# A change to a kernel

A Trainium2 kernel in raw Bass. Each change is traced through the code before it is run; then its result is given, and at the end why.

## The inputs

From the reference program:

~~~python
D_MODEL = 2048
BATCH = 1
SEQ = 512
DEPTH = 1
MIX_W = D_MODEL
ATT_W = MIX_W // 2
HEAD_DIM = 128
N_ATT_HEADS = ATT_W // HEAD_DIM
CONV_W = MIX_W // 4
CONV_TAPS = 3
POOL_W = MIX_W - ATT_W - CONV_W
POOL_WINDOWS = (2, 4, 8, 16)
POOL_GROUP = POOL_W // len(POOL_WINDOWS)
Q_BLOCK = 128
LN_EPS = 1e-5
DEEPNORM_ALPHA = (2 * DEPTH) ** 0.25
DEEPNORM_BETA = (8 * DEPTH) ** -0.25
IN_WIDTHS = (ATT_W, ATT_W, ATT_W, ATT_W, N_ATT_HEADS,
             CONV_W, CONV_W, CONV_W, CONV_W, POOL_W, POOL_W)
IN_W = sum(IN_WIDTHS)
IN_SPLITS = tuple(sum(IN_WIDTHS[:i + 1]) for i in range(len(IN_WIDTHS) - 1))
CHUNK = 64
D_MIX = D_MODEL
ATTN_WIDTH = D_MIX // 2
SSD_WIDTH = D_MIX - ATTN_WIDTH
ATTN_HEAD_DIM = 128
ATTN_Q_HEADS = ATTN_WIDTH // ATTN_HEAD_DIM
ATTN_KV_HEADS = 2
ROPE_THETA = 500000.0
ROPE_PARTIAL_DIV = 4
IDX_HEADS = 16
IDX_HEAD_DIM = 64
IDX_TOPK_MAX = 256
SSD_HEAD_DIM = 64
SSD_HEADS = SSD_WIDTH // SSD_HEAD_DIM
SSD_GROUPS = 4
SSD_STATE = 128
SSD_CONV = 4
def setup_inputs(seed=0):
    out = dict(first_inputs(seed))
    for name, value in second_inputs(seed + 1).items():
        if name != "x":
            out[name + "_2"] = value
    return out
def setup_inputs(seed=0):
    import zlib
    import numpy as np
    out = dict(_drawn_inputs(seed))
    spreads = {}
    factors = {'pool_scale': 4.027, 'conv_b_2': 8.0, 'd_skip_2': 2.692, 'ln_b_2': 5.569}
    for name, (base, spread) in spreads.items():
        noise = np.random.default_rng([zlib.crc32(name.encode()), seed]).standard_normal(out[name].shape)
        drawn = base * np.exp(spread * noise) if base else spread * noise
        out[name] = __import__('jax').numpy.asarray(drawn.astype(out[name].dtype))
    for name, factor in factors.items():
        out[name] = (out[name] * factor).astype(out[name].dtype)
    return out
~~~

## The kernel

This version passes the check below. Parts that the changes do not touch are left out, as marked.

~~~python
from contextlib import ExitStack, contextmanager
import concourse.bass as bass
from concourse import mybir
import numpy as np
P = 128
S = 512
D = 2048
QB = S // P
KT = D // P
UNIT = 1024
UK = UNIT // P
HEADS = 8
SSD_HEADS = 16
# ... lines 14 to 17 left out
ALPHA = 2.0 ** 0.25
# ... lines 19 to 26 left out
T_MISC = T_BACK1 + 28
T_SSD = T_MISC + 1
# ... lines 29 to 34 left out
HALF = D // 2
NORM_CUTS = [(0, 1024, D)] * (QB - 1) + [(0, 1024, 1536, D)]
STORED = [16 * QB, 16 * QB + 16 * (2 * QB + 1)]
# ... lines 38 to 41 left out
HALVES = [(of, pair) for of in SEVEN for pair in range(2)]
# ... lines 43 to 49 left out
FIRST_OF = {"C21": "S3", "C22": "S3", "C12": "S2", "C11": "A11"}
LAST_OF = {"C21": "A11", "C22": "S1", "C11": "A12", "C12": "S4"}
SUMMED = ["S3 0:4", "S3 4:8", "S2 0:4", "S2 4:7", "S2 7:8", "S1 0:4", "S1 4:8", "S4 0:4", "S4 4:8"]
CUT = ["S3 0:4", "S3 4:8", "S2 0:4", "S2 4:7", "S2 7:8", "S1 0:4", "S1 4:8", "S4 0:4", "S4 4:8"]
# ... lines 54 to 60 stand in the diff
X_CUTS = [(0, 1), (1, 2)] + [(k, k + 2) for k in range(2, KT, 2)]
PC = {}
NPAR = 0
for _name, _n in (("b_f", 1), ("conv_w", 12), ("pool_scale", 4), ("conv_w2", 64), ("conv_b2", 16),
# ... lines 65 to 90 left out
def block_kernel(nc, x_t, x_rows, w_fg, stream, params, pool_w, ln1, ln2, rope_idx, rope_qk, out):
    fp32, fp32r = mybir.dt.float32, mybir.dt.float32r
    ACT, ALU, AX = mybir.ActivationFunctionType, mybir.AluOpType, mybir.AxisListType.X
    MULT, ADD, SUB, MIN, MAX = ALU.mult, ALU.add, ALU.subtract, ALU.min, ALU.max
    h_rows = nc.dram_tensor("h_rows", [S, D], fp32, kind="Internal").ap()
# ... lines 96 to 99 left out
    with ExitStack() as ctx:
# ... lines 101 to 107 left out
        feats = sb("feats", [P, KT, S])
        raw_at = nc.sbuf_base
        raw = sb("raw", [P, 4, UNIT])
# ... lines 111 to 126 left out
        bias = sb("bias", [P, QB, S])
        probs = sb("probs", [P, QB, S])
# ... lines 129 to 132 left out
        wide = sb("wide", [P, D])
# ... lines 134 to 162 left out
        pair_units = [[t[:, 2 * i:2 * i + 2, :].rearrange("p a b -> p (a b)") for t in (bias, probs) for i in range(2)],
                      [probsT[:, 2 * i:2 * i + 2, :].rearrange("p a b -> p (a b)") for i in range(2)]
                      + [wide[:, UNIT * i:UNIT * i + UNIT] for i in range(2)]]
# ... lines 166 to 192 left out
        last_buf = feats[:, 14:16, :].rearrange("p a b -> p (a b)")[:, S - 16:2 * S]
        gamma = probsT[:, :, :].rearrange("p a b -> p (a b)")
        beta = wide[:, :]
        xdt = wide[:, 0:1024].rearrange("p (c f) -> p c f", c=QB)
        states = wide[:, 1024:2048].rearrange("p (c f) -> p c f", c=QB)
        resid = [bias, probs]
# ... lines 199 to 206 left out
        def row(r):
            return feats[:, 4 * r:4 * r + 4, :].rearrange("p a b -> p (a b)")
        def half_row(r, i):
            return row(r)[:, HALF * i:HALF * i + HALF]
# ... lines 211 to 226 left out
        HALF_SETS = [B[0:2], B[2:4], [ACC[1], ACC[0]], [O, M]]
        SET_OF = [0, 1, 2, 3, 0, 1, 2, 3, 0, 1, 2, 3, 2, 3]
        TURNED = [B, B, B, [O, M, B[0], B[1]]]
# ... lines 230 to 236 left out
        hi_ready, lo_ready, unit_used = sem("hi_ready"), sem("lo_ready"), sem("unit_used")
# ... lines 238 to 261 left out
        split_ready = sem("split_ready")
        pool_in, pool_done = sem("pool_in"), sem("pool_done")
        resid_loaded = [sem("resid_loaded0"), sem("resid_loaded1")]
        ln_loaded, resid_made = sem("ln_loaded"), sem("resid_made")
# ... lines 266 to 269 left out
        rows_turned, rows_stored = sem("rows_turned"), sem("rows_stored")
        rest_scaled, act_scaled, bank_scaled = sem("rest_scaled"), sem("act_scaled"), sem("bank_scaled")
        ln1_loaded = sem("ln1_loaded")
# ... lines 273 to 292 left out
        def _(sp):
# ... lines 294 to 296 left out
            def load_x(c):
                k0, k1 = X_CUTS[c]
                sp.dma_start(feats[:, k0:k1, :], x_t[:, k0:k1, :]).then_inc(x_loaded[c], 16)
# ... lines 300 to 330 left out
            def load_back(tile, u):
# ... lines 332 to 342 left out
                of, pair = HALVES[n // 4]
# ... lines 344 to 357 left out
            def store_round(unit, k, t):
                sp.wait_ge(second_made, t + 1)
                for i, of in enumerate(("S2", "S1", "A22", "S3")):
                    sp.dma_start(sums2_dram[at(MADE_UNITS[of] + unit), :, S * k:S * k + S].rearrange("u p n -> p (u n)"),
                                 wide[:, S * i:S * i + S]).then_inc(second_stored, 16)
# ... lines 363 to 368 left out
            def load_back2(tile, u):
                m, s = tile // 2, 2 * (tile % 2) + u
                n = 2 * (tile - T_BACK2) + u
                if n - 4 in SPLIT2:
                    sp.wait_ge(split_ready, len(SPLIT) + SPLIT2.index(n - 4) + 1)
                sp.wait_ge(lo_ready, 4 * m + s - 7)
                of, pair = HALVES2[n // 4]
# ... lines 376 to 382 left out
            def load_decay(g, of, bufs):
                for r in range(4):
                    row = SSD_HEADS * of + 4 * g + r
                    sp.dma_start(bufs[r], decay_dram[row:row + 1, :].to_broadcast([P, S])).then_inc(decay_loaded[of][r], 16)
# ... lines 387 to 429 left out
            for r in range(2):
                for i in range(2):
                    sp.wait_ge(rest_normed, 2 * r + i + 1)
                    sp.dma_start(out[P * r:P * r + P, NORM_CUTS[r][i]:NORM_CUTS[r][i + 1]], norm_part(r, i)).then_inc(rows_stored, 16)
            sp.wait_ge(rows_stored, STORED[1])
# ... lines 435 to 486 left out
        def _(pe):
# ... lines 488 to 492 left out
            def project_first():
# ... lines 494 to 514 left out
                last.then_inc(unit_used, 2)
            def project(tile, acc_before, planes_cut=None, after={}):
# ... lines 517 to 519 left out
                for u in range(2):
                    s = 2 * p + u
                    pe.wait_ge(lo_ready, 4 * m + s - 3)
                    for k in range(UK):
# ... lines 524 to 530 left out
                        if k == UK - 1:
                            last.then_inc(unit_used, 1)
                        if e in after:
                            after[e]()
            def project_half(tile, half, acc_before=None, after_unit={}):
# ... lines 536 to 539 left out
                for u in range(2):
# ... lines 541 to 543 left out
                    for k in range(UK):
                        e = u * UK + k
                        if e % 4 == 0:
                            pe.wait_ge(planes_ready, 32 + 4 * (2 * half + 1) + e // 4 + 1)
# ... lines 548 to 551 left out
                    if half == 1:
                        last.then_inc(unit_used, 1)
# ... lines 554 to 604 left out
            warm.then_inc(unit_used, 2)
# ... lines 606 to 662 left out
            def project_sevens(after_unit):
                for h, (of, pair) in enumerate(HALVES):
# ... lines 665 to 673 left out
                    for u in range(4):
# ... lines 675 to 683 left out
                        last.then_inc(unit_used, 1)
# ... lines 685 to 687 left out
                for i in range(2):
                    for n in range(4 * h, 4 * h + 4):
# ... lines 690 to 692 left out
                        if i:
                            last.then_inc(unit_used, 1)
# ... lines 695 to 715 left out
            def wait_unit2(n):
                m, p = tile_at(T_BACK2, n // 2)
                if n in SPLIT2:
                    pe.wait_ge(split_ready, len(SPLIT) + SPLIT2.index(n) + 1)
                else:
                    pe.wait_ge(lo_ready, 4 * m + 2 * p + n % 2 - 3)
            def project_sevens2(after_unit):
                for h, (of, pair) in enumerate(HALVES2):
# ... lines 724 to 732 left out
                    for u in range(4):
# ... lines 734 to 742 left out
                        last.then_inc(unit_used, 1)
# ... lines 744 to 746 left out
                for i in range(2):
                    for n in range(4 * h, 4 * h + 4):
# ... lines 749 to 751 left out
                        if i:
                            last.then_inc(unit_used, 1)
                        elif n == 4 * h + 3:
                            last.then_inc(rows_summed, 1)
            def turn_rows(r, blocks=range(4)):
                pe.wait_ge(rows_scaled, r + 1)
                pe.wait_ge(rest_scaled, r + 1)
                for b in blocks:
# ... lines 760 to 767 left out
                    last.then_inc(rows_turned, 1)
# ... lines 769 to 787 left out
            def idx_scores(t, i):
# ... lines 789 to 798 left out
                for half in range(2):
                    lanes = slice(64 * half, 64 * half + 64)
                    bank = scores_of(t, i, half)
                    if t == NARROW + 1 and bank is M:
                        pe.wait_ge(ssd_exp, EXP_STEPS * (GROUPS - 1) + 5)
                    mm(bank[:, 0:n], QI[t][lanes, P * i:n], k_idx[lanes, 0:n]).then_inc(idx_scored, 1)
# ... lines 805 to 834 left out
            def ssd_heads(g, pair):
                pe.wait_ge(ssd_vec, VEC_STEPS * g + 10 + 2 * pair)
# ... lines 837 to 911 left out
        def _(act):
            step = Steps(act, act_steps)
            def signal(ins, s, value):
                ins.then_inc(s, 1)
                act.wait_ge(s, value)
# ... lines 917 to 919 left out
            def round_unit(m, s, value=None, used=None):
                act.wait_ge(unit_used, 4 * m + s - 3 if used is None else used)
# ... lines 922 to 928 left out
            def take(tile, dst, count, func=ACT.Copy):
                m, p = tile
                act.wait_ge(unit_used, 4 * m + 2 * p + 2)
# ... lines 932 to 936 left out
            def head_exps(a):
                for i in range(QB):
                    n = P * (i + 1)
                    act.wait_ge(logits_ready, 4 * a + i + 1)
                    signal(nc.scalar.activation(probs[:, i, 0:n], probs[:, i, 0:n], ACT.Exp, bias=nmax[:, i:i + 1],
                                                scale=-1.0, accum_out=rowsum[:, i:i + 1]),
                           probs_ready, 4 * a + i + 1)
            def load_cum_row(a):
                act.dma_start(cum_rows, cum_dram[a:a + 1, :].to_broadcast([P, S])).then_inc(cum_loaded, 16)
            def cut_hi(k, value, cols=slice(0, S)):
                signal(nc.scalar.activation(planes_hi[:, k, cols], feats[:, k, cols], ACT.Copy), plane_hi, value)
            def cut_second(start, end):
                for n in range(start, end):
                    signal(nc.scalar.activation(planes_hi[:, n, :], feats[:, SECOND_SLOTS[n], :], ACT.Copy), plane_hi, 48 + n + 1)
            def cut_early(blk, first, after_four=None):
                act.wait_ge(unit_used, 2 * first - 1)
                if blk:
                    act.wait_ge(planes_summed, len(SUMMED) + 1)
                    cut_second(0, EARLY[1])
# ... lines 956 to 961 left out
            act.dma_start(feats[:, 0:1, :], x_t[:, 0:1, :]).then_inc(x_loaded[0], 16)
# ... lines 963 to 993 left out
            signal(nc.scalar.activation(xs, M[0:HEADS, :], ACT.Identity,
                                        bias=par[0:HEADS, PC["b_f"]:PC["b_f"] + 1]), acc_taken, 1)
# ... lines 996 to 1001 left out
            signal(nc.scalar.activation(ls, ls, ACT.Ln, bias=1.0), fg_turn, 2)
# ... lines 1003 to 1058 left out
            def cut_sum(part):
                name, k = part[:2], slice(int(part[3]), int(part[5]))
                if name == "S3":
                    act.wait_ge(pool_in, 3)
                if name == "S1":
                    act.wait_ge(unit_used, 2 * T_BACK1)
                if name == "S4":
# ... lines 1066 to 1071 stand in the diff
                    act.wait_ge(unit_used, 2 * T_BACK2 + (16 if name == "S4" else 24))
                act.wait_ge(planes_summed, len(SUMMED) + max(i for i, c in enumerate(SUMMED2) if c == part or c == name) + 1)
                src = feats[:, k, LEFT] if name == "S4" else feats[:, UK + k.start:UK + k.stop, LEFT if name == "S1" else RIGHT]
                dst = planes_hi[:, k, RIGHT] if name == "S4" else sum_hi[0][:, k, :]
                signal(nc.scalar.activation(dst, src, ACT.Copy), sum_cut, len(CUT) + CUT2.index(part) + 1)
            for n in range(4):
# ... lines 1078 to 1083 left out
                        cut_sum(part)
                t = tile_at(T_POOL, 2 * n + 1)
                if n < 3:
                    turn_round(t)
# ... lines 1088 to 1093 stand in the diff
                    round_unit(m, 2 * p + n % 2)
                def round_range(start, end):
                    for n in range(start, end):
                        round_back(n)
                def load_rows(r0, dst):
                    for r in (r0, r0 + 1):
                        act.dma_start(dst[r - r0], rows_in[P * r:P * r + P, :]).then_inc(resid_loaded[r0 // 2], 16)
                act.wait_ge(unit_used, 2 * first)
                if blk == 0:
# ... lines 1103 to 1111 left out
                    load_rows(0, [t[:, :, :].rearrange("p a b -> p (a b)") for t in resid])
# ... lines 1113 to 1117 left out
                    for n in range(9, 44):
# ... lines 1119 to 1124 left out
                        if n == 20:
                            act.wait_ge(planes_ready, 32)
                            act.wait_ge(planes_summed, len(SUMMED))
                            load_rows(2, [row(2), row(3)])
                        if n == 21:
                            cut_sum("S4 0:4")
                            cut_sum("S4 4:8")
                else:
                    a = 2 * HEADS - 1
                    cut_second(EARLY[1], 8)
# ... lines 1135 to 1140 stand in the diff
                    round_back(8)
                    cut_second(12, 15)
# ... lines 1143 to 1150 stand in the diff
                    cut_sum2("S2 4:8")
                    round_range(15, 21)
                    cut_sum2("S4 0:4")
                    round_back(21)
# ... lines 1155 to 1161 stand in the diff
                    round_back(29)
# ... lines 1163 to 1174 stand in the diff
                    act.wait_ge(var_ready, n)
                    signal(nc.scalar.activation(rstd[:, r, 0:1], mv[:, r, 1:2], ACT.Sqrt, bias=EPS), root_ready, n)
                def scale_rows(r, part):
                    n = 4 * blk + r + 1
                    act.wait_ge(rstd_ready, n)
                    signal(nc.scalar.activation(part, part, ACT.Identity, bias=rstd[:, r, 1:2], scale=rstd[:, r, 0:1]),
                           rows_scaled, n)
                def store_rows(r):
                    for i in range(len(NORM_CUTS[r]) - 1):
                        act.wait_ge(rest_normed, 2 * r + i + 1)
                        act.dma_start(out[P * r:P * r + P, NORM_CUTS[r][i]:NORM_CUTS[r][i + 1]], norm_part(r, i))\
                            .then_inc(rows_stored, 16)
                def cut_turned(r, blocks=range(4)):
                    for b in blocks:
                        n, bank = 4 * r + b + 1, TURNED[r][b]
                        if b < 2:
                            act.wait_ge(rows_turned, n)
                            for k in range(4):
                                cols, e = bank[:, P * k:P * k + P], 4 * b + k
                                ins = nc.scalar.activation(cols, cols, ACT.Identity,
                                                           bias=par[:, PC["ln1_b"] + e:PC["ln1_b"] + e + 1],
                                                           scale=par[:, PC["ln1_g"] + e:PC["ln1_g"] + e + 1])
                            signal(ins, act_scaled, 2 * r + b + 1)
                        else:
                            act.wait_ge(bank_scaled, 2 * r + b - 1)
# ... lines 1200 to 1208 stand in the diff
                    scale_rows(0, half_row(0, 0))
                    root(1)
                    round_back(45)
                    scale_rows(1, half_row(1, 0))
# ... lines 1213 to 1221 left out
                    scale_rows(2, half_row(2, 0))
                    round_back(58)
                    root(3)
                    round_back(59)
# ... lines 1226 to 1233 stand in the diff
                    root(1)
                    round_range(53, 56)
                    root(2)
# ... lines 1237 to 1242 left out
            turn_round(tile_at(T_MISC, 0))
            R = [bias[0:SSD_HEADS, k, :] for k in range(4)]
# ... lines 1245 to 1247 left out
            signal(nc.scalar.activation(R[1], R[1], ACT.Ln, bias=1.0), prep_turn, 2)
# ... lines 1249 to 1259 left out
            def ssd_tile(it, k):
# ... lines 1261 to 1278 left out
                elif k >= 4:
                    if it >= 2:
                        act.wait_ge(feat_done, 16 + 2 * (it - 1))
                    if it == 1:
                        act.wait_ge(rows_stored, STORED[0])
# ... lines 1284 to 1288 left out
            def ssd_root(g):
                act.wait_ge(ssd_mm, squared(g))
                n = EXP_STEPS * g + 5
                signal(nc.scalar.activation(gT[:, :], M[:, :], ACT.Ln, bias=EPS, scale=1.0 / 256), ssd_exp, n)
                signal(nc.scalar.activation(gT[:, :], gT[:, :], ACT.Exp, scale=-0.5), ssd_exp, n + 1)
            def relu_scores(t):
                for i in range(1, QB):
                    for half in range(2):
                        n = 6 * t + 2 * i - 1 + half
# ... lines 1298 to 1303 left out
                        signal(nc.scalar.activation(relu_of(t, i, half)[:, 0:w], scores_of(t, i, half)[:, 0:w], ACT.Relu),
# ... lines 1305 to 1310 left out
                if second is not None:
                    relu_scores(second)
                round_unit(m + 1, 2 * p + 1)
# ... lines 1314 to 1319 stand in the diff
                    if 0 < it < GROUPS and k == 2:
                        for r in range(4):
                            ssd_exps(it - 1, r)
# ... lines 1323 to 1331 left out
            for k, dst in enumerate((kT[:, 0, :], kT[:, 1, :], feats[:, 2, :], feats[:, 3, :])):
# ... lines 1333 to 1378 left out
            back_and_norm(1, T_BACK2, h_rows)
        @block.vector
        def _(dve):
            V = nc.vector
            step = Steps(dve, dve_steps)
            def signal(ins, s, value):
                ins.then_inc(s, 1)
                dve.wait_ge(s, value)
            def stt(o, a, scalar, b, op0, op1):
                return V.scalar_tensor_tensor(out=o, in0=a, scalar=scalar, in1=b, op0=op0, op1=op1)
# ... lines 1389 to 1392 left out
            def cut_lo(k, value):
                dve.wait_ge(plane_hi, value)
                signal(V.tensor_sub(planes_lo[:, k, :], feats[:, k, :], planes_hi[:, k, :].bitcast(fp32)),
                       planes_ready, value)
            def cut_second(start, end):
                for n in range(start, end):
                    dve.wait_ge(plane_hi, 48 + n + 1)
                    signal(V.tensor_sub(planes_lo[:, n, :], feats[:, SECOND_SLOTS[n], :], planes_hi[:, n, :].bitcast(fp32)),
                           planes_ready, 48 + n + 1)
            def sum_round(t):
                dve.wait_ge(second_loaded, 64 * (t + 1))
                b11, b12, b21, b22 = (wide[:, S * i:S * i + S] for i in range(4))
# ... lines 1405 to 1408 left out
            def logit_bias(a):
                dve.wait_ge(cum_loaded, 16 * (a + 1))
                for i in range(QB):
                    n = P * (i + 1)
                    step(stt(bias[:, i, 0:n], cum_rows[:, 0:n], cumN[:, i, at(a)], causal[:, S - n:S], SUB, ADD))
            def head_softmax(a):
                for i in range(QB):
                    n = P * (i + 1)
                    dve.wait_ge(scores_done, 4 * a + i + 1)
                    step(stt(probs[:, i, 0:n], B[i][:, 0:n], -SCALE, bias[:, i, 0:n], MULT, ADD))
                    signal(V.tensor_reduce(nmax[:, i:i + 1], probs[:, i, 0:n], AX, MIN), logits_ready, 4 * a + i + 1)
            def head_scale(a):
                for i in range(QB):
# ... lines 1422 to 1424 left out
                    signal(V.tensor_scalar(probs[:, i, 0:n], probs[:, i, 0:n], rinv[:, i:i + 1], None, MULT),
                           probs_scaled, 4 * a + i + 1)
            def head_finish(a, tile, count, gate_taken, src=O):
                dve.wait_ge(pv_done, a + 1)
                dve.wait_ge(acc_taken, gate_taken)
                signal(V.tensor_mul(feats[:, at(tile), :].rearrange("p a n -> p (a n)"), src[:, :], gate[:, :]),
# ... lines 1431 to 1532 left out
            def cut_pairs(start, end):
                for n in range(start, end, 2):
                    k, cols = slice(n, n + 2), LEFT if n < UK else slice(0, S)
                    dve.wait_ge(plane_hi, 16 + n + 2)
                    V.tensor_sub(planes_lo[:, k, cols], feats[:, k, cols], planes_hi[:, k, cols].bitcast(fp32)).then_inc(planes_ready, 2)
# ... lines 1538 to 1553 left out
            def read_half(h, rows=range(2), value=None):
                of, pair = HALVES[h]
                for i in rows:
                    for block in BLOCKS_OF[of]:
                        r, db = i + (2 if block[1] == "1" else 0), 2 * pair + (block[2] == "2")
                        whole = feats[:, 4 * r + db, :]
                        kept = whole if r >= 2 else resid[r][:, db, :]
                        dst, bank = whole if LAST_OF[block] == of else kept, HALF_SETS[SET_OF[h]][i][:, :]
# ... lines 1562 to 1575 left out
            def half_done(h):
                dve.wait_ge(unit_used, 2 * T_BACK1 + 4 * (h + 1))
# ... lines 1578 to 1594 left out
            for n, g in enumerate((3, 2, 1, 0)):
# ... lines 1596 to 1606 left out
                step(stt(tmp[:, :], src[:, 16:16 + S], 1.0 / w, padded[:, 16:16 + S], MULT, SUB))
# ... lines 1608 to 1615 left out
                signal(stt(feats[:, 12 + n, :], O[:, :], col("pool_scale", g), pool_gate, MULT, MULT),
# ... lines 1617 to 1624 left out
            def back_and_norm(blk, first):
                def take_sevens():
                    dve.wait_ge(resid_loaded[0], 32)
# ... lines 1628 to 1652 left out
                    dve.wait_ge(resid_loaded[1], 32)
# ... lines 1654 to 1697 left out
                def scales(r):
# ... lines 1699 to 1701 left out
                    signal(V.tensor_scalar(rstd[:, r, 1:2], mv[:, r, 0:1], rstd[:, r, 0:1], -1.0, MULT, MULT),
                           rstd_ready, n)
                def norm_rows(r):
                    for i in range(len(NORM_CUTS[r]) - 1):
                        c0, c1 = NORM_CUTS[r][i], NORM_CUTS[r][i + 1]
                        part = norm_part(r, i)
                        step(stt(part, part, mv[:, r, 0:1], gamma[:, c0:c1], SUB, MULT))
# ... lines 1709 to 1711 left out
                        signal(stt(part, part, rstd[:, r, 0:1], beta[:, c0:c1], MULT, ADD),
                               rest_normed, 2 * r + i + 1)
                def scale_rest(r):
                    part = half_row(r, 1)
                    signal(V.tensor_scalar(part, part, rstd[:, r, 0:1], rstd[:, r, 1:2], MULT, ADD), rest_scaled, r + 1)
                def scale_turned(r):
                    for b in (2, 3):
                        dve.wait_ge(rows_turned, 4 * r + b + 1)
                        for k in range(4):
                            cols, e = TURNED[r][b][:, P * k:P * k + P], 4 * b + k
                            ins = V.tensor_scalar(cols, cols, col("ln1_g", e), col("ln1_b", e), MULT, ADD)
# ... lines 1723 to 1731 left out
                def read_second(h, rows=range(2), value=None):
                    of, pair = HALVES2[h]
                    for i in rows:
                        bank = SETS2[SET2_OF[h]][i][:, :]
                        c11, c12 = (feats[:, 4 * (2 + i) + 2 * pair + c, :] for c in range(2))
# ... lines 1737 to 1743 stand in the diff
                            ins = V.tensor_add(bias[:, 2 * i + pair, :], bias[:, 2 * i + pair, :], bank)
                        elif of == "S4":
                            ins = stt(c12, c12, ALPHA, bank, MULT, ADD)
                        elif of == "S1":
                            step(V.tensor_add(c22, c22, bank))
                            ins = V.tensor_add(c12, c12, bank)
                            known = [(i, 1, c22), (2 + i, 1, c12)]
                        elif of == "A22":
# ... lines 1752 to 1758 stand in the diff
                        else:
                            step(ins)
                        for r, c, whole in known:
                            step(V.bn_stats(stats[:, r, 2 * pair + c, :], whole))
                def split_second(n):
                    tile = T_BACK2 + n // 2
                    s = 2 * (tile % 2) + n % 2
                    dve.wait_ge(hi_ready, 4 * (tile // 2) + s - 3)
                    signal(V.tensor_sub(w_lo[:, s, :], raw[:, s, :], w_hi[:, s, :].bitcast(fp32)), split_ready,
                           len(SPLIT) + SPLIT2.index(n) + 1)
                def second_done(h):
                    dve.wait_ge(unit_used, 2 * T_BACK2 + 4 * (h + 1))
                def sum_planes2(part):
# ... lines 1772 to 1774 left out
                    if name == "S2":
                        ins = V.tensor_sub(feats[:, ssd, RIGHT], feats[:, heads, RIGHT], feats[:, ssd, RIGHT])
                    elif name == "S4":
                        ins = V.tensor_sub(feats[:, heads, LEFT], feats[:, heads, LEFT], feats[:, ssd, RIGHT])
                    else:
                        ins = V.tensor_add(feats[:, ssd, LEFT], feats[:, ssd, LEFT], feats[:, ssd, RIGHT])
                    signal(ins, planes_summed, len(SUMMED) + SUMMED2.index(part) + 1)
                def low_sum2(part):
                    name, k, n = part[:2], slice(int(part[3]), int(part[5])), len(CUT) + CUT2.index(part) + 1
                    dve.wait_ge(sum_cut, n)
# ... lines 1785 to 1810 stand in the diff
                    cut_second(15, KT)
                    sum_planes2("S2 0:4")
                    sum_planes2("S2 4:8")
# ... lines 1814 to 1820 left out
                    split_second(19)
                    read_second(3)
                    low_sum2("S4 0:4")
                    low_sum2("S4 4:8")
# ... lines 1825 to 1848 stand in the diff
                    known2(1)
                    dve.wait_ge(ln_loaded, 32)
                    norm_rows(0)
# ... lines 1852 to 1881 left out
            R = [bias[0:SSD_HEADS, k, :] for k in range(4)]
            misc, rates = ACC[T_MISC % 2], B[0][0:SSD_HEADS, :]
            dve.wait_ge(unit_used, 2 * T_MISC + 2)
            step(V.tensor_scalar(R[0], misc[64:80, :], par[0:SSD_HEADS, PC["dt_bias"]:PC["dt_bias"] + 1], None, ADD))
            signal(stt(R[1], R[0], -1.0, R[0], MULT, MIN), prep_turn, 1)
            step(V.tensor_scalar(R[3], misc[96:112, :], W_IDX_SCALE, None, MULT))
            signal(V.tensor_copy(k_idx[0:64, :], misc[0:64, :]), acc_taken, T_MISC - SK + 1)
            step(V.memset(R[2], 1.0))
            dve.wait_ge(prep_turn, 2)
            step(stt(R[0], R[0], 0.0, R[1], MAX, ADD))
            step(V.tensor_scalar(rates, R[0], ea[:, 0:1], -1.0, MULT, MULT))
            for c in range(QB):
                chunk = slice(P * c, P * c + P)
                step(V.tensor_tensor_scan(cumT[:, chunk], R[2][:, chunk], rates[:, chunk], 0.0, MULT, ADD))
            for c in range(QB):
                chunk, end = slice(P * c, P * c + P), P * c + P - 1
                ins = V.tensor_scalar(R[1][:, chunk], cumT[:, chunk], -1.0, cumT[:, end:end + 1], MULT, ADD)
# ... lines 1899 to 1915 left out
            def conv_tile(n):
# ... lines 1917 to 1921 left out
                dve.wait_ge(unit_used, 2 * (T_SSD + n) + 2)
                dve.wait_ge(acc_taken, T_SSD - SK + n)
                src, dst, ch = ACC[(T_SSD + n) % 2], XBC[it % 2][:, k, :], 4 * it + k
                step(V.tensor_scalar(dst, src[:, :], col("conv_w2", 4 * ch + 3), col("conv_b2", ch), MULT, ADD))
                for back in (1, 2, 3):
                    ins = stt(dst[:, back:S], src[:, 0:S - back], col("conv_w2", 4 * ch + 3 - back), dst[:, back:S], MULT, ADD)
# ... lines 1928 to 1931 left out
            def ssd_rows(g):
# ... lines 1933 to 1935 left out
                for t, src in ((0, O), (1, M)):
                    dve.wait_ge(ssd_mm, turned(g, 3 + t))
                    for col_of, dst in ((dtN, xdt), (wN, states)):
                        for h in range(2):
                            d = dst[:, :, P * t + 64 * h:P * t + 64 * h + 64]
                            x = src[:, :].rearrange("p (c f) -> p c f", c=QB)[:, :, 64 * h:64 * h + 64]
                            ins = V.tensor_mul(d, x, col_of[:, :, at(4 * g + 2 * t + h)].to_broadcast([P, QB, 64]))
# ... lines 1943 to 1961 left out
            def ssd_carry(g):
                dve.wait_ge(ssd_mm, MM_STEPS * g + 5)
                step(V.tensor_copy(states[:, 1, :], B[3][:, 0:256]))
                for c in (1, 2):
                    new, old = states[:, c + 1, :], states[:, c, :]
                    dec = chunk_decay[:, c, at(4 * g, 4)].unsqueeze(2).to_broadcast([P, 4, 64])
# ... lines 1968 to 1973 left out
            def ssd_gated(g):
                dve.wait_ge(ssd_mm, MM_STEPS * g + 9)
                dve.wait_ge(acc_taken, T_SSD - SK + 6 * g + 6)
                for t in range(2):
                    sq, z = SQ[t], Z[g % 2][t]
                    step(stt(sq, XBC[g % 2][:, 2 + t, :], col("d_skip", 2 * g + t), B[1 + t][:, :], MULT, ADD))
# ... lines 1980 to 1984 left out
            def ssd_normed(g):
                dve.wait_ge(ssd_exp, EXP_STEPS * g + 6)
                for t in range(2):
                    signal(stt(feats[:, HEADS + 2 * g + t, :], Z[g % 2][t], col("norm_w", 2 * g + t), gT[:, :],
                               MULT, MULT), feat_done, 17 + 2 * g + t)
            def sum_scores(t, blocks=range(1, QB)):
                for i in blocks:
                    for half in range(2):
                        n = 6 * t + 2 * i - 1 + half
                        w = P * (i + 1)
                        dve.wait_ge(relu_done, n)
                        relu, wi = relu_of(t, i, half)[:, 0:w], widxN[:, i, 2 * t + half:2 * t + half + 1]
                        if t == 0 and half == 0:
                            ins = V.tensor_scalar(bias[:, i, 0:w], relu, wi, None, MULT)
                        else:
                            ins = stt(bias[:, i, 0:w], relu, wi, bias[:, i, 0:w], MULT, ADD)
                        signal(ins, idx_summed, n)
# ... lines 2002 to 2013 stand in the diff
                    ssd_gated(it - 2)
                ssd_rows(g)
                scores = B[0][:, :].rearrange("p (c n) -> p c n", c=QB)
                step(V.tensor_mul(scores, scores, upper[:, :].unsqueeze(1).to_broadcast([P, QB, P])))
                if it == 1:
                    dve.wait_ge(rows_stored, STORED[0])
# ... lines 2020 to 2032 left out
                if it == 1:
                    dve.wait_ge(rope_i_loaded, 16)
                    rope(k_idx, k_idx, 64, rope_i, swap8, None, 0, bias[:, 0, :])
# ... lines 2036 to 2065 left out
            for i in range(1, QB):
                step(V.memset(bias[0:64, i, P * i + 64:P * i + P], INADMISSIBLE))
# ... lines 2068 to 2088 left out
            for r in range(TOPK // 8):
# ... lines 2090 to 2098 left out
                for i in range(1, QB):
# ... lines 2100 to 2102 left out
                    V.max(top8[:, i, :], bias[:, i, 0:n]).then_inc(keys_found, 1)
                for i in range(1, QB):
                    n = P * (i + 1)
                    dve.wait_ge(keys_found, 3 * r + i)
                    V.match_replace(bias[:, i, 0:n], top8[:, i, :], bias[:, i, 0:n], TAKEN).then_inc(keys_taken, 1)
            dve.wait_ge(keys_taken, 3 * (TOPK // 8))
            for i in range(1, QB):
                n = P * (i + 1)
                step(V.tensor_scalar(bias[:, i, 0:n], bias[:, i, 0:n], TAKEN, BIG, ALU.not_equal, MULT))
            step(V.memset(bias[:, 0, 0:P], 0.0))
            step(V.memset(bias[0:64, 0, 64:P], BIG))
# ... lines 2114 to 2123 left out
            signal(V.tensor_sub(feats[:, UK:KT, RIGHT], feats[:, UK:KT, LEFT], feats[:, UK:KT, RIGHT]), planes_summed, len(SUMMED) + 1)
# ... lines 2125 to 2129 left out
            cut_second(0, 4)
            head_finish(2 * HEADS - 2, HEADS - 2, 23 + HEADS, T_HEAD2 - SK + 2 * HEADS - 2)
            a = 2 * HEADS - 1
            cut_second(4, 6)
            head_softmax(a)
            cut_second(6, 8)
# ... lines 2136 to 2138 left out
def rope_table(rows, cols):
    rot = cols // 4
    half = rot // 2
    f32 = np.float32
    inv = np.power(f32(500000.0), -np.arange(half, dtype=f32) * f32(2.0) / f32(rot), dtype=f32)
# ... lines 2144 to 2147 left out
    table[:, 0:half, 0] = cos
    table[:, half:rot, 0] = cos
    table[:, 0:half, 1] = -sin
    table[:, half:rot, 1] = sin
    return table.reshape(P, 2, S)
def tile_units(w, cols):
    t = np.zeros((D, P), np.float32)
# ... lines 2155 to 2227 left out
~~~

## The check

Each version is built for the chip and then run in the instruction-level simulator with its race detector on. The run must end, and the outputs must be finite and agree with the reference within bounds. A version can fail by a data race, a semaphore race, a deadlock, NaN or inf, wrong values, a read of memory that it has not written, or a refusal by the build. The simulator fills memory that was never written with NaN and refuses most reads of bytes that still belong to an earlier tile.

## Change 1, to the kernel above

~~~diff
--- before.py
+++ after.py
@@ -54,7 +54,8 @@
 HALVES2 = [(of, pair) for of in ["A11", "S3", "S2", "S4", "S1", "A22", "A12"] for pair in range(2)]
 SET2_OF = [0, 1, 2, 3, 0, 1, 0, 1, 2, 3, 0, 1, 2, 3]
 STREAMED2 = {"A11": 0, "A12": 16, "S4": 24}
-SPLIT2 = [19, 23, 27, 39, 43, 47]
+SPLIT2 = [19, 23, 27, 29, 31, 35, 39, 43]
+SECOND_HALF_AT = 2
 CUT2 = ["S2 0:4", "S2 4:8", "S4 0:4", "S4 4:8", "S1 0:4", "S1 4:8"]
 SUMMED2 = ["S3", "S2 0:4", "S2 4:8", "S4", "S1"]
 LEFT, RIGHT = slice(S // 2, S), slice(0, S // 2)
@@ -1066,6 +1067,14 @@
                     act.wait_ge(unit_used, 2 * T_BACK1 + 8)
                 act.wait_ge(planes_summed, SUMMED.index(part) + 1)
                 signal(nc.scalar.activation(sum_of(name)[:, k, :], sum_src(part), ACT.Copy), sum_cut, CUT.index(part) + 1)
+            def load_affine(half):
+                for i in range(2):
+                    act.dma_start(wide[:, HALF * i:HALF * i + HALF], ln1[i:i + 1, HALF * half:HALF * half + HALF].to_broadcast([P, HALF]))\
+                        .then_inc(ln1_loaded, 16)
+            def store_resid():
+                act.wait_ge(resid_made, 2)
+                for r in range(QB):
+                    act.dma_start(h_rows[P * r:P * r + P, :], row(r)).then_inc(rows_stored, 16)
             def cut_sum2(part):
                 name, k = part[:2], slice(int(part[3]), int(part[5]))
                 if name != "S2":
@@ -1088,6 +1097,8 @@
                 else:
                     cut_early(0, T_BACK1, lambda: round_unit(t[0] + 1, 2 * t[1]))
                 take(t, padded[:, 16:16 + S], T_POOL + 2 * n + 2)
+            def col_blocks(r, c):
+                return h_rows[P * r:P * r + P, :].rearrange("p (b n) -> p b n", b=4)[:, c:c + 3:2, :]
             def back_and_norm(blk, first, rows_in):
                 def round_back(n):
                     m, p = tile_at(first, n // 2)
@@ -1135,6 +1146,9 @@
                     head_exps(a)
                     round_range(4, 7)
                     round_probs(a)
+                    act.wait_ge(rows_stored, STORED[0])
+                    for i in range(2):
+                        act.dma_start(probs[:, 2 * i:2 * i + 2, :], col_blocks(2 + i, 0)).then_inc(resid_loaded[1], 16)
                     round_back(7)
                     act.wait_ge(feat_done, 31)
                     cut_second(8, 12)
@@ -1143,8 +1157,8 @@
                     round_range(9, 12)
                     act.wait_ge(feat_done, 32)
                     cut_second(15, KT)
-                    act.dma_start(gamma, ln1[0:1, :].to_broadcast([P, D])).then_inc(ln1_loaded, 16)
-                    act.dma_start(beta, ln1[1:2, :].to_broadcast([P, D])).then_inc(ln1_loaded, 16)
+                    act.dma_start(gamma, ln2[0:1, :].to_broadcast([P, D])).then_inc(ln_loaded, 16)
+                    act.dma_start(beta, ln2[1:2, :].to_broadcast([P, D])).then_inc(ln_loaded, 16)
                     round_range(12, 14)
                     cut_sum2("S2 0:4")
                     round_back(14)
@@ -1155,7 +1169,6 @@
                     cut_sum2("S4 4:8")
                     round_range(22, 24)
                     act.wait_ge(sums_ready, len(CUT) + 4)
-                    act.wait_ge(rows_stored, STORED[0])
                     load_rows(0, [row(0), row(1)])
                     round_range(24, 29)
                     cut_sum2("S1 0:4")
@@ -1163,12 +1176,9 @@
                     cut_sum2("S1 4:8")
                     round_range(30, 32)
                     act.wait_ge(sums_ready, len(CUT) + 6)
-                    load_rows(2, [row(2), row(3)])
-                    round_range(32, 42)
-                    act.wait_ge(resid_made, QB)
-                    act.dma_start(gamma, ln2[0:1, :].to_broadcast([P, D])).then_inc(ln_loaded, 16)
-                    act.dma_start(beta, ln2[1:2, :].to_broadcast([P, D])).then_inc(ln_loaded, 16)
-                    round_range(42, 52)
+                    for i in range(2):
+                        act.dma_start(feats[:, 4 * (2 + i) + 1:4 * (2 + i) + 4:2, :], col_blocks(2 + i, 1)).then_inc(resid_loaded[1], 16)
+                    round_range(32, 52)
                 load_table(ACT.Sqrt)
                 def root(r):
                     n = 4 * blk + r + 1
@@ -1200,9 +1210,6 @@
                         signal(nc.scalar.activation(
                             planes_hi[:, 4 * b:4 * b + 4, P * r:P * r + P],
                             bank[:, :].rearrange("p (k n) -> p k n", k=4), ACT.Copy), plane_hi, 32 + n)
-                def store_z(r):
-                    act.wait_ge(rest_scaled, r + 1)
-                    act.dma_start(h_rows[P * r:P * r + P, :], row(r)).then_inc(rows_stored, 16)
                 if blk == 0:
                     root(0)
                     round_back(44)
@@ -1226,8 +1233,8 @@
                     scale_rows(3, half_row(3, 0))
                     cut_turned(2)
                     cut_turned(3)
-                    for r in range(QB):
-                        store_z(r)
+                    act.wait_ge(unit_used, 2 * T_MISC)
+                    load_affine(0)
                 else:
                     root(0)
                     round_back(52)
@@ -1314,6 +1321,11 @@
             for it in range(GROUPS + 1):
                 for k in range(6):
                     ssd_tile(it, k)
+                    if it == 0 and k == SECOND_HALF_AT:
+                        act.wait_ge(resid_made, 1)
+                        load_affine(1)
+                    if it == 0 and k == 5:
+                        store_resid()
                     if it == 1 and k == 0:
                         act.wait_ge(rows_stored, STORED[0])
                         act.dma_start(rope_i, rope_idx).then_inc(rope_i_loaded, 16)
@@ -1737,7 +1749,8 @@
                         c21, c22 = (feats[:, 4 * i + 2 * pair + c, :] for c in range(2))
                         known = []
                         if of == "A11":
-                            ins = V.tensor_copy(probs[:, 2 * i + pair, :], bank)
+                            kept = probs[:, 2 * i + pair, :]
+                            ins = stt(kept, kept, ALPHA, bank, MULT, ADD)
                         elif of == "S3":
                             ins = V.tensor_copy(bias[:, 2 * i + pair, :], bank)
                         elif of == "S2":
@@ -1752,7 +1765,7 @@
                             ins = V.tensor_add(c21, c21, bank)
                             known = [(i, 0, c21)]
                         else:
-                            ins = V.tensor_add(c11, c11, bank)
+                            ins = V.tensor_add(c11, probs[:, 2 * i + pair, :], bank)
                             known = [(2 + i, 0, c11)]
                         if i == rows[-1]:
                             signal(ins, parts_taken, 15 + (value or h + 1))
@@ -1785,26 +1798,20 @@
                     src = feats[:, k, LEFT] if name == "S4" else feats[:, UK + k.start:UK + k.stop, LEFT if name == "S1" else RIGHT]
                     lo, hi = (planes_lo[:, k, RIGHT], planes_hi[:, k, RIGHT]) if name == "S4" else (sum_lo[0][:, k, :], sum_hi[0][:, k, :])
                     signal(V.tensor_sub(lo, src, hi.bitcast(fp32)), sums_ready, n)
-                def make_resid(r):
-                    step(V.tensor_mul(row(r), row(r), gamma))
-                    signal(V.tensor_add(row(r), row(r), beta), resid_made, r + 1)
                 def fold(r):
-                    if r < 2:
-                        for c in range(2):
-                            part = feats[:, 4 * r + c:4 * r + c + 3:2, :]
-                            step(stt(part, part, ALPHA, bias[:, 2 * r:2 * r + 2, :], MULT, ADD))
-                    else:
-                        part, i = feats[:, 4 * r:4 * r + 3:2, :], 2 * (r - 2)
-                        step(stt(part, part, ALPHA, probs[:, i:i + 2, :], MULT, ADD))
+                    for c in range(2):
+                        part = feats[:, 4 * r + c:4 * r + c + 3:2, :]
+                        step(stt(part, part, ALPHA, bias[:, 2 * r:2 * r + 2, :], MULT, ADD))
                 def known2(r):
                     signal(V.bn_aggr(mv[:, r, :], stats[:, r, :, :]), var_ready, QB + r + 1)
                 if blk == 0:
                     take_sevens()
                 else:
                     a = 2 * HEADS - 1
+                    cut_second(8, 15)
                     second_done(0)
+                    dve.wait_ge(resid_loaded[1], 64)
                     read_second(0)
-                    cut_second(8, 15)
                     head_finish(a, HEADS - 1, 32, T_HEAD2 - SK + 2 * HEADS, B[0])
                     second_done(1)
                     read_second(1)
@@ -1825,24 +1832,20 @@
                     second_done(4)
                     split_second(23)
                     read_second(4)
-                    dve.wait_ge(ln1_loaded, 32)
-                    dve.wait_ge(resid_loaded[0], 64)
-                    make_resid(0)
                     second_done(5)
                     split_second(27)
                     read_second(5)
-                    make_resid(1)
                     low_sum2("S1 0:4")
                     low_sum2("S1 4:8")
+                    split_second(29)
+                    dve.wait_ge(resid_loaded[0], 64)
                     fold(0)
+                    split_second(31)
                     fold(1)
-                    dve.wait_ge(resid_loaded[1], 64)
-                    for r in (2, 3):
-                        make_resid(r)
-                        fold(r)
+                    dve.wait_ge(resid_loaded[1], 96)
                     for h in range(6, 12):
                         second_done(h)
-                        if 4 * h + 7 in SPLIT2 and h >= 8:
+                        if 4 * h + 7 in SPLIT2:
                             split_second(4 * h + 7)
                         read_second(h)
                     known2(0)
@@ -2002,12 +2005,25 @@
             def rope_q_idx(t):
                 dve.wait_ge(acc_taken, T_IDX - SK + t + 1)
                 rope(QI[t], QI[t], P, rope_i, swap8, idx_roped, t + 1, padded[:, 16:16 + S])
+            def make_resid(half):
+                dve.wait_ge(ln1_loaded, 32 * (half + 1))
+                dve.wait_ge(rows_turned, 4 * QB)
+                for r in range(QB):
+                    part = half_row(r, half)
+                    step(V.tensor_mul(part, part, wide[:, 0:HALF]))
+                    ins = V.tensor_add(part, part, wide[:, HALF:D])
+                    if r < QB - 1:
+                        step(ins)
+                    else:
+                        signal(ins, resid_made, half + 1)
             conv_tile(0)
             take_prepared()
             conv_tile(1)
+            make_resid(0)
             conv_tile(2)
             take_decay()
             conv_tile(3)
+            make_resid(1)
             for it in range(1, GROUPS + 1):
                 g = it - 1
                 if it >= 2:
~~~

### Trace

1. The hunks in order.
 - SPLIT2 goes from six to eight units: 47 leaves; 29, 31 and 35 join. SECOND_HALF_AT = 2.
 - New `load_affine(half)`, into `wide`, on ln1_loaded. New `store_resid`, four stores of `row(r)` to h_rows, on rows_stored.
 - New `col_blocks`, a view of h_rows.
 - ACT, blk 1: two DMAs fill `probs` from rows 2 and 3 (resid_loaded[1]). gamma/beta are loaded from ln2 earlier, the rows_stored wait moves up, and the odd column blocks of rows 2 and 3 load later. The ln1 loads and the resid_made wait go.
 - `store_z` goes; `load_affine(0)` follows `unit_used >= 2*T_MISC`.
 - SSD loop: `load_affine(1)` and `store_resid` at it = 0.
 - DVE `read_second`: A11 accumulates ALPHA*probs, A12 writes c11 from probs.
 - DVE blk 1: `fold` is uniform, per-row `make_resid` goes, `cut_second(8,15)` moves ahead, splits of 29 and 31 are added, and the loop guard `h >= 8` goes.
 - DVE: new `make_resid(half)` between conv tiles.

2. rows_stored. STORED = [64, 64 + 16*9 = 208]. `store_resid` issues 4 DMAs of 16, total 64. Before the change four `store_z` gave the same 64. The readers of h_rows in blk 1 now come after `act.wait_ge(rows_stored, STORED[0])`, ahead of the probs loads. The counts agree.

3. resid_loaded[1]. Block 0 leaves 32 (rows 2 and 3). The probs loads add 32, giving 64, and DVE waits 64 before `read_second(0)`. The feats loads add 32, giving 96, and DVE waits 96 before the loop. Could the later pair fill the count for 64? It is issued only after `sums_ready >= len(CUT)+6`, which DVE signals in `low_sum2("S1 4:8")`, after its wait for 64. Closed. resid_loaded[0]: 32 then 64, unchanged.

4. Column blocks. `col_blocks(r, c)` views [P, 4, 512] and takes c, c+2, so [P, 2, 512]. For c = 0 it fills probs[:, 2i:2i+2], index 2i+pair being block 2*pair of row 2+i. In `read_second`, c11 is feats[4*(2+i)+2*pair], the same block. A11 computes ALPHA*h + bank in probs, and A12 writes c11 = probs + bank before any read of c11 in the printed lines. For c = 1 the slots 4*(2+i)+1 and +3 are c12. S4 does `stt(c12, c12, ALPHA, bank)`, but its position is index 3 in HALVES2, halves 6 and 7, read in the loop after the wait for 96. The following S1 adds to c12. Arithmetic consistent.

5. Affine halves. `load_affine(0)` puts gamma in wide[0:1024] and beta in wide[1024:2048]: 32 on ln1_loaded. `make_resid(0)` waits 32 and rows_turned 16, so PE has finished its turns of the rows. It signals resid_made 1 on the last add, with every earlier op stepped. ACT waits 1 before overwriting `wide`; `make_resid(1)` waits 64. Is there a cycle? ACT tiles 0 to 2 of it = 0 precede the load; DVE reaches `make_resid(0)` after conv_tile(1), so ACT can supply tile 1 first. `store_resid` waits 2 after k = 5, and DVE needs conv tiles 2 and 3, both supplied before. No cycle shows. xdt and states in `wide` are written by DVE later, in its own order.

6. gamma/beta from ln2. Both go to the buffers and place where ln1 went; ln_loaded reaches 32, and `dve.wait_ge(ln_loaded, 32)` stands before `norm_rows(0)`. Nothing printed reads ln1 from them in blk 1 any more. Closed.

7. `cut_second(8,15)` now precedes `read_second(0)`. It needs ACT's plane_hi for slots 8 to 14, with `round_back(8)` between, which needs an early unit used by PE. The bank waits at PE's half 1 are left out, so this ordering cannot be completed from the printed lines.

8. SPLIT2 on DVE. Each call waits hi_ready, then does `V.tensor_sub(w_lo[:, s, :], raw[:, s, :], w_hi[:, s, :])` and increments split_ready by 1. Let L = len(SPLIT). Wanted values: 19 is L+1, 23 is L+2, 27 is L+3, 29 is L+4, 31 is L+5, 35 is L+6, 39 is L+7, 43 is L+8.
 DVE order: 19, 23, 27, then 29, `fold(0)`, 31, `fold(1)`, then the loop `for h in range(6, 12)` with `if 4 * h + 7 in SPLIT2`.
 - h = 6: 4*6+7 = 31. It is in SPLIT2, so `split_second(31)` runs again.
 - h = 7: 35. h = 8: 39. h = 9: 43. h = 10: 47, not in the list. h = 11: 51, not.
 Nine increments stand against eight values. Formerly `h >= 8` kept 31 out, and 31 was not in the list either.

9. Does anything hold off others until the second split of 31? The first brings split_ready to L+5. In `load_back2`, n = 35 waits `split_ready >= L + SPLIT2.index(31) + 1` = L+5, met by the first call, besides a lo_ready value no later than that unit's. Units 31 and 35 are two tiles apart, so `2 * (tile % 2) + u` gives the same s. SP's DMA may therefore write raw[:, s] with unit 35 while DVE, after `fold(1)` and `second_done(6)` (units to 27 used), reads raw[:, s] a second time. No printed wait joins the two.

10. The write side. PE's `wait_unit2(31)` waits L+5, met by the first call, and then reads w_lo[:, s] in half 7 (units 28 to 31). The second call rewrites w_lo[:, s] with only `unit_used` for unit 27 and the old hi_ready value behind it. Engines run in parallel and are ordered only by semaphores (the Trainium skill, "Trainium Architecture — The Big Picture"). PE's read and DVE's write are unordered.

11. The count afterwards. The second call makes L+6, which is what PE awaits for unit 35 and SP for loading 39, before the split of 35 has run. PE may read w_lo before unit 35's low part is there. The increments come from one engine in order, so it is the memory accesses that go unordered rather than the semaphore itself. Everything still advances, so no hang arises from a surplus increment.

12. Forecast: the duplicate split of unit 31 at h = 6 is present on every schedule, and it leaves DVE's read of raw and write of w_lo unordered with SP's DMA and PE's matmuls. The race detector should report this before any value comparison. Wrong values are the secondary outcome; the unseen bank waits of step 7 are a lesser doubt.

Verdict before the run: it fails with a data race (chance of passing: 4 in 100).

### Result

The version failed with a data race.

~~~text
RaceCondition: Single-core race (core 0)
READ(raw) without proper synchronization with prior op WRITE(raw) that updates raw_loaded3 to 1248, but this READ only waited on raw_loaded3 >= 1232. The prior op is SDMA packets on HWDGE queue of SP (qSPDynamicHW) engines 0,1,2,3,4,5,6,7,8,9,10,11,12,13,14,15 (#542 on engine 0).
Prior Instruction I-975 :  SP DMACopy wait:S[lo_ready]>=304 out=[dt.float32@raw_set+3072:[[4096, 128], [1, 1024]]] in=[dt.float32@sums2_dram_set+3538944:[[1024, 128], [1, 1024]]] queue=qSPDynamicHW mode=Copy oob_is_err=True cce_op=AluOpType.bypass single_packet=False ant_dge_precooked=True  update:S[raw_loaded3]+=16
Current Instruction I-14025 : DVE TensorTensor wait:S[hi_ready]>=304 out=[dt.float32r@w_lo_set+3072:[[4096, 128], [1, 1024]]] in=[dt.float32@raw_set+3072:[[4096, 128], [1, 1024]], dt.float32@w_hi_set+3072:[[4096, 128], [1, 1024]]] op=AluOpType.subtract  update:S[split_ready]++1
~~~

## Trying a fix

Steps 8 and 9 found it: DVE's read of raw at hi_ready 304 is likely the second `split_second(31)`. SP's load in the message waits lo_ready 304, so it is four units later, likely 35, and brings raw_loaded3 to 1248. The loop must skip 31 yet keep 35.

~~~diff
--- before.py
+++ after.py
@@ -1846,5 +1846,5 @@
                     for h in range(6, 12):
                         second_done(h)
-                        if 4 * h + 7 in SPLIT2:
+                        if 4 * h + 7 in SPLIT2 and h >= 7:
                             split_second(4 * h + 7)
                         read_second(h)
~~~

The loop now splits 35, 39 and 43 at h = 7, 8 and 9, so eight increments meet eight listed values, in list order. Unit 31 keeps its one early split, and later loads wait for the right count. No memory or wait is added. The remaining doubt is what the first race could hide: the moved `cut_second(8, 15)`, the early loads into `probs`, and the use of `wide` by left-out lines. Chance of passing: 86 in 100.

The patched version passed the check.

The run confirms that keeping 31 out of the loop ends the race and that nothing else in the change fails the check; the patched version was not run on a chip. It cures the fault, adds no order and gives up nothing of the change. Dropping the early `split_second(31)` would also leave eight calls, but was not run. The unit numbers 31 and 35 were likely ones, since T_BACK2 is left out.

## Why change 1 failed

The rule is from the code: one split and one increment for each SPLIT2 entry, and the slot of `raw` is free for the next load after that increment. Before the change 31 was not in SPLIT2, and `h >= 8` let the loop split only 39, 43 and 47. A chip could be harmed too: the skill page says engines meet only through semaphores, so `w_lo` can be built from mixed units, and PE can pass its wait for unit 35 early. Not run there.

The trace in hindsight. The forecast was right. Step 8 decided it by running the loop by hand, and step 9 likely named the pair in the message. The patched version also has neither the `w_lo` rewrite of step 10 nor the early count of step 11; no run shows those two separately. Step 7 rested on left-out lines about bank waits; that doubt is settled only for the simulator, since the patched version keeps `cut_second(8, 15)` where the change put it.

To carry over. When a list such as SPLIT2 changes, or the guard of a loop that tests membership in it does, list every call per entry, both outside and inside the loop, and check that each happens once and in list order, since the waits go by the count of increments.
